# A change to a kernel

A Trainium2 kernel in raw Bass. Each change is traced through the code before it is run; then its result is given, and at the end why.

## The inputs

From the reference program:

~~~python
D_MODEL = 1024
BATCH = 1
SEQ = 256
DEPTH = 2
N_MIXERS = 2
N_POOL_GROUPS = 4
POOL_GROUP = D_MODEL // N_POOL_GROUPS
POOL_WINDOWS = (2, 4, 8, 16)
N_HEADS = 16
QK_NOPE = 64
QK_ROPE = 32
V_HEAD = 64
Q_LORA = D_MODEL // 4
KV_LORA = D_MODEL // 8
ROPE_THETA = 10000.0
D_FF = 11 * D_MODEL // 4
Q_BLOCK = 128
EPS = 1e-6
N_MOD = 9
N_POOL_LAYERS = (DEPTH + 1) // 2
N_MLA_LAYERS = DEPTH // 2
ATTN_SCALE = (QK_NOPE + QK_ROPE) ** -0.5
DEPTH_2 = 1
N_HEADS_A = 8
N_KV_HEADS_A = 2
HEAD_DIM_A = 64
IDX_HEADS = 8
IDX_DIM = 64
TOPK_MAX = 256
CONV_CH = 512
CONV_WIDTH = 31
N_MEM = 256
MEM_HEADS = 4
MEM_HEAD_DIM = 128
N_BRANCHES = 3
N_GROUPS = 4
EXPERTS_PER_GROUP = 8
N_EXPERTS = N_GROUPS * EXPERTS_PER_GROUP
TOP_K_INNER = 2
D_FF_EXPERT = 256
IN_COLS = sum(SPLIT_SIZES)
_drawn_inputs = setup_inputs
def setup_inputs(seed=0):
    out = dict(first_inputs(seed))
    for name, value in second_inputs(seed + 1).items():
        if name != "x":
            out[name + "_2"] = value
    return out
def setup_inputs(seed=0):
    import zlib
    import numpy as np
    out = dict(_drawn_inputs(seed))
    spreads = {}
    factors = {'pool_b': 2.883,
     'mla_q_norm': 4.269,
     'g_mix_2': 3.305,
     'b_gate_2': 8.0,
     'g_qa_2': 8.0,
     'g_ka_2': 8.0,
     'g_idx_k_2': 5.437,
     'conv_b_2': 8.0,
     'ln_g_2': 15.05,
     'ln_b_2': 37.712,
     'g_mem_2': 8.0,
     'g_qm_2': 8.0,
     'g_km_2': 8.0,
     'b_rg_2': 64.0,
     'b_re_2': 58.167,
     'g_ffn_2': 7.681}
    for name, (base, spread) in spreads.items():
        noise = np.random.default_rng([zlib.crc32(name.encode()), seed]).standard_normal(out[name].shape)
        drawn = base * np.exp(spread * noise) if base else spread * noise
        out[name] = __import__('jax').numpy.asarray(drawn.astype(out[name].dtype))
    for name, factor in factors.items():
        out[name] = (out[name] * factor).astype(out[name].dtype)
    return out
~~~

## The kernel

This version passes the check below. Parts that the changes do not touch are left out, as marked.

~~~python
from contextlib import ExitStack
import numpy as np
import concourse.bass as bass
from concourse import mybir
F32 = mybir.dt.float32
F32R = mybir.dt.float32r
I32 = mybir.dt.int32
AF = mybir.ActivationFunctionType
ALU = mybir.AluOpType
AX_X = mybir.AxisListType.X
P = 128
T = 2
S = 256
D = 1024
KD = D // P
# ... lines 16 to 18 left out
NRAW = 6
NUNIT = 6
NADA = 3
NFF = 11
# ... lines 23 to 34 left out
ADA_FIRST = [(0, 0), (0, 2), (0, 1), (0, 3)]
ADA_AT = {}
# ... lines 37 to 46 left out
    def put(self, *name):
        self.n += 1
        if name:
            self.same(*name)
        return 1
# ... lines 52 to 66 left out
class Engine:
    def __init__(self, e, sem, values, end):
        self.e, self.sem, self.values, self.end = e, sem, values, end
        self.top = {}
        self.unit_at = self.chunk_at = self.split_at = 0
        self.later, self.rate, self.after = Later(), 1.5, None
        self.holder = {}
    def wait_ge(self, sem, value):
        if value > self.top.get(sem.name, 0):
            self.e.wait_ge(sem, value)
            self.top[sem.name] = value
    def own(self):
        self.wait_ge(self.sem, self.values.n)
# ... lines 80 to 92 left out
    def add(self, step, name=None):
        self.steps.append([step, next(step), name])
# ... lines 95 to 110 left out
def plan(I):
    chunks, units = [], []
    def rows(key, w, k0, kk, c0, n, conv=True):
        v = w.rearrange("(k p) n -> p k n", p=P)[:, k0:k0 + kk, c0:c0 + n]
        chunks.append((key, [(v, 0)], kk, n, conv))
    def block(key, w, c0, n, K=KD):
        for k0 in range(0, K, 4):
            rows(key, w, k0, 4, c0, n)
    def wide(key, w, r0):
        v = w[r0:r0 + 256, :].rearrange("(k p) n -> p k n", p=P)
        chunks.append((key, [(v, 0)], 2, D, True))
# ... lines 122 to 139 stand in the diff
    chunks.append((("pw",), [(I["pool_w"][0].rearrange("g (k p) n -> p (g k) n", p=P), 0)], 8, 256, False))
    block(("kv",), I["w_mem_kv_2"][0], 512, 512)
    ffn(0, 1)
    ffn(1, 0)
    block(("mi",), I["mla_w_in"][0], 0, 416)
# ... lines 145 to 151 left out
    ffn(1, 1)
    for _, c0, n in PROJ:
# ... lines 154 to 163 left out
    for _ in range(2):
# ... lines 165 to 170 left out
    for m, (key, pieces, kk, n, conv) in enumerate(chunks):
        if conv:
            units += [(m, h, kk // 2, n) for h in range(2)]
    return chunks, units, main
def build(nc, I, out_ap):
    ctx = ExitStack()
    with ctx:
# ... lines 178 to 181 left out
        pe_done, act_done, dve_done = sem("pe_done"), sem("act_done"), sem("dve_done")
        tp, ta, tv = Values(), Values(), Values()
        PS = ctx.enter_context(nc.psum_tensor("banks", [P, 8, 512], F32))
        PB = [PS[:, i, :] for i in range(8)]
        raw = [sb(f"raw{i}", [P, CHUNK]) for i in range(NRAW)]
        uh = [sb(f"uh{i}", [P, UNIT], F32R) for i in range(NUNIT)]
        ul = [sb(f"ul{i}", [P, UNIT], F32R) for i in range(NUNIT)]
        ident = sb("ident", [P, P])
        x = sb("x", [P, T, D])
        hh = sb("hh", [P, KD, S], F32R)
        hl = sb("hl", [P, KD, S], F32R)
# ... lines 193 to 202 left out
        ngc = sb("ngc", [P, 96])
# ... lines 204 to 215 left out
        lh = lambda k, t: hh[:, k, t * P:(t + 1) * P]
        ll = lambda k, t: hl[:, k, t * P:(t + 1) * P]
# ... lines 218 to 299 left out
        dg = [v[:, t, h * P:(h + 1) * P] for v in (mask, score) for t in range(T) for h in range(2)]
# ... lines 301 to 320 left out
        for u, (m, h, kk, n) in enumerate(units):
            unit_of[m, h] = u
        ring = [sem(f"ring{i}") for i in range(NRAW)]
        ada_ring = [sem(f"ada_ring{i}") for i in range(NADA)]
        landed, fills = [], [0] * NRAW
# ... lines 326 to 328 left out
        def take_unit(eng, key):
            u = eng.unit_at
            m, h, kk, n = units[u]
            assert chunks[m][0][:len(key)] == key, (chunks[m][0], key)
            assert m == eng.chunk_at, (m, eng.chunk_at, key)
            eng.unit_at += 1
            eng.chunk_at += h
            return u, kk, n
        def take_raw(eng, key):
            m = eng.chunk_at
            k, pieces, kk, n, conv = chunks[m]
# ... lines 340 to 342 left out
        def stream(sp, lo, hi):
            for m in range(lo, hi):
                if m >= NRAW:
                    if chunks[m - NRAW][4]:
                        sp.wait_ge(dve_done, tv("lo", unit_of[m - NRAW, 1]))
                    else:
                        sp.wait_ge(pe_done, tp("raw", m - NRAW))
                key, pieces, kk, n, conv = chunks[m]
                slot = raw[m % NRAW][:, 0:kk * n].rearrange("p (k n) -> p k n", n=n)
                for v, c0 in pieces:
                    sp.e.dma_start(slot[:, :, c0:c0 + v.shape[-1]], v).then_inc(ring[m % NRAW], 16)
# ... lines 354 to 359 left out
        def split_high(act, upto):
            while may_split(act, upto):
                u = act.split_at
                m, h, kk, n = units[u]
                w, r = kk * n, u % NUNIT
                act.wait_ge(ring[m % NRAW], landed[m])
                if u >= NUNIT:
                    act.wait_ge(pe_done, tp("used", u - NUNIT))
                act.e.activation(uh[r][:, 0:w], raw[m % NRAW][:, h * w:(h + 1) * w], AF.Copy).then_inc(
                    act_done, ta.put("hi", u))
                act.split_at += 1
        def split_low(dve, upto):
            while may_split(dve, upto):
                u = dve.split_at
                m, h, kk, n = units[u]
                w, r = kk * n, u % NUNIT
                dve.wait_ge(act_done, ta("hi", u))
                dve.e.tensor_tensor(ul[r][:, 0:w], raw[m % NRAW][:, h * w:(h + 1) * w], uh[r][:, 0:w].bitcast(F32),
                                    ALU.subtract).then_inc(dve_done, tv.put("lo", u))
                dve.split_at += 1
        def units_act(act, key, K, mid=None, end=None, mid_k=None):
            k = 0
            while k < K:
                split_high(act, act.unit_at + NUNIT - 1)
                u, kk, n = take_unit(act, key)
# ... lines 385 to 394 left out
        def held_act(act, key, held, ahead=0):
            split_high(act, act.unit_at + held + ahead - 1)
            for _ in range(held):
                take_unit(act, key)
                act.unit_done()
        def held_dve(dve, key, held, ahead=0):
            split_low(dve, dve.unit_at + held + ahead - 1)
            for _ in range(held):
                take_unit(dve, key)
                dve.unit_done()
        def units_dve(dve, key, K, mid=None, mid_k=None):
            k = 0
            while k < K:
                split_low(dve, dve.unit_at + NUNIT - 1)
                u, kk, n = take_unit(dve, key)
# ... lines 410 to 417 left out
        def tile_products(pe, u, kk, n, k, t, lhi, llo, ready, banks, s0, s1, cols=None):
            r = u % NUNIT
            hi = uh[r][:, 0:kk * n].rearrange("p (k n) -> p k n", n=n)
            lo = ul[r][:, 0:kk * n].rearrange("p (k n) -> p k n", n=n)
            pe.wait_ge(dve_done, tv("lo", u))
            for j in range(kk):
                for c in range((n + 511) // 512) if cols is None else cols:
                    w = min(512, n - c * 512)
                    o = PB[banks[c]][:, 0:w]
                    a, b = lhi(k + j, t), llo(k + j, t)
                    wh, wl = hi[:, j, c * 512:c * 512 + w], lo[:, j, c * 512:c * 512 + w]
                    if k + j == s0:
                        pe.take(banks[c])
                    ready(k + j, t)
                    pe.e.matmul(o, a, wh, start=k + j == s0, stop=False)
                    pe.e.matmul(o, a, wl, start=False, stop=False)
                    mm = pe.e.matmul(o, b, wh, start=False, stop=k + j == s1)
            return mm
        def linear(pe, key, K, lhi, llo, ready, banks, first=True, last=True, mid=None, tiles=T, done=None,
                   by_tile=False, mid_k=None):
            k = 0
            while k < K:
                u, kk, n = take_unit(pe, key)
                if mid is not None and k >= (K // 2 if mid_k is None else mid_k):
                    mid()
                    mid = None
                for t in range(tiles):
                    mm = tile_products(pe, u, kk, n, k, t, lhi, llo, ready, banks[t], 0 if first else -1,
                                       K - 1 if last else -1)
                    if by_tile and k + kk == K and t < tiles - 1:
                        mm.then_inc(pe_done, tp.put(*done, t))
                mm.then_inc(pe_done, tp.put("used", u))
                k += kk
                if k == K and by_tile:
                    tp.same(*done, tiles - 1)
                elif k == K and done is not None:
                    tp.same(*done)
                pe.unit_done()
        def linear_by_tile(pe, key, held, k0, K, lhi, llo, ready, banks, begin=True, mid=None, done=None,
                           mid_at=None):
            got = [take_unit(pe, key) for _ in range(held)]
            for t in range(T):
                k = k0
                for i, (u, kk, n) in enumerate(got):
# ... lines 462 to 465 left out
                    if t == T - 1:
                        mm.then_inc(pe_done, tp.put("used", u))
                assert k == K
                if t < T - 1:
                    mm.then_inc(pe_done, tp.put(*done, t))
# ... lines 471 to 475 left out
        def loaded(name):
            if name not in L:
                L[name] = sem(f"load_{name}")
            return L[name]
        def keep_busy(pe, b, n):
            pe.take(b)
            pe.wait_ge(loaded("ident"), 16)
            pe.wait_ge(loaded("sum4"), 16)
            for _ in range(n):
                pe.e.matmul(PB[b][:, 0:P], ident[:, :], sum4[:, :], start=True, stop=True)
        def skip_raw(eng, key):
            take_raw(eng, key)
        def idle(*weights):
            for w in weights:
                yield w
        def ada_parts_pe(pe, a, b):
            i, j = a
            r = i * 18 + j
            got = [take_raw(pe, ("ada", i, j)) for _ in range(2)]
            pe.wait_ge(loaded("ident"), 16)
            pe.wait_ge(loaded("ada_b"), 16)
            pe.take(b)
            pe.e.matmul(PB[b][0:32, :], ident[0:36, r:r + 1].to_broadcast([36, 32]), adab[0:36, :],
                        start=True, stop=False)
            pe.wait_ge(act_done, ta("sc"))
            for k in range(KD):
                m, w = got[k // 4]
                g = (k + 1) % 4
                pe.wait_ge(ring[m % NRAW], landed[m])
                mm = pe.e.matmul(PB[b][32 * g:32 * g + 32, :], sc[:, k:k + 1].to_broadcast([P, 32]), w[:, k % 4, :],
                                 start=(k < 3), stop=(k >= 4))
                if k % 4 == 3:
                    mm.then_inc(pe_done, tp.put("raw", m))
            tp.same("ada_p", a)
            pe.frees(b, act_done, ta, "ada_c", a)
        def ada_skip(eng, a):
            for _ in range(2):
                skip_raw(eng, ("ada",) + a)
        def ada_copy_act(act, a, b, buf):
            act.wait_ge(pe_done, tp("ada_p", a))
            act.own()
            act.e.activation(buf, PB[b], AF.Copy).then_inc(act_done, ta.put("ada_c", a))
        def gate_piece(a):
            return (a[1] // 2) % 3 == 2
# ... lines 520 to 523 left out
        def ada_total_pe(pe, a, b, buf):
            pe.wait_ge(act_done, ta("ada_c", a))
            pe.wait_ge(loaded("sum4"), 16)
            pe.take(b)
            if gate_piece(a):
                mm = pe.e.matmul(PB[b], sum4[:, :], buf, start=True, stop=True)
            else:
                mm = ada_columns_pe(pe, b, buf, sum4[:, 0:1])
            mm.then_inc(pe_done, tp.put("ada_t", a))
            pe.frees(b, dve_done, tv, "ada_e", a)
        def ada_end_dve(dve, a, b):
            i, j = a
            s, kind, half = i * 3 + j // 6, (j // 2) % 3, j % 2
            dve.wait_ge(pe_done, tp("ada_t", a))
            if kind == 2:
                g = G[s % 3][:, half * 512:half * 512 + 512]
                dve.wait_ge(loaded(f"G{s}"), 16)
                dve.e.scalar_tensor_tensor(g, PB[b], 1.0, g, ALU.add, ALU.mult).then_inc(
                    dve_done, tv.put("ada_e", a))
                return
            dst, src = ab[:, s, 1 - kind, half * 4:half * 4 + 4], PB[b][:, 0:4]
            if kind == 0:
                dve.e.tensor_copy(dst, src).then_inc(dve_done, tv.put("ada_e", a))
                return
            gc_ = ngc[:, i * 48 + (s % 3) * 16 + half * 4:i * 48 + (s % 3) * 16 + half * 4 + 4]
            dve.e.scalar_tensor_tensor(dst, src, 1.0, gc_, ALU.add, ALU.mult).then_inc(dve_done, tv.put("ada_e", a))
        def total_step_pe(pe, w, a, b, buf):
            yield w
            ada_total_pe(pe, a, b, buf)
        def end_step_dve(dve, w, a, b):
            yield w
            ada_end_dve(dve, a, b)
# ... lines 556 to 560 left out
            v = I["ada_w"][i].rearrange("(k p) n -> p k n", p=P)[:, 4 * c:4 * c + 4, j * 512:(j + 1) * 512]
            pool.e.dma_start(ada_raw[m % NADA], v).then_inc(ada_ring[m % NADA], 16)
        def ada_loads_pool(pool, i, s):
            for b in range(NFF):
                if (i, s, b) in ADA_AT:
# ... lines 566 to 571 stand in the diff
            for k in range(KD):
                yield 0.75
                m = 2 * n + k // 4
                w = ada_raw[m % NADA][:, k % 4, :]
                dve.wait_ge(ada_ring[m % NADA], 16 * (m // NADA + 1))
# ... lines 577 to 588 left out
            dve.wait_ge(loaded("ident"), 16)
            dve.wait_ge(loaded("ada_b"), 16)
            dve.own()
            dve.e.scalar_tensor_tensor(buf[0:36, :], adab[0:36, :], ident[0:36, r:r + 1], buf[0:36, :], ALU.mult,
                                       ALU.add).then_inc(dve_done, tv.put("ada_s", a))
        def ada_sum_pe(pe, w, a, b):
            yield w
            pe.wait_ge(dve_done, tv("ada_s", a))
            pe.take(b)
            buf = acc[ADA_DVE.index(a) % 2]
            if gate_piece(a):
                mm = pe.e.matmul(PB[b], ones[:, :], buf, start=True, stop=True)
            else:
                mm = ada_columns_pe(pe, b, buf, ones[:, 0:1])
            mm.then_inc(pe_done, tp.put("ada_t", a))
            pe.frees(b, dve_done, tv, "ada_e", a)
# ... lines 605 to 607 left out
        def rstd_dve(dve, q, dst, ss, n, weight=1.0, o=0):
# ... lines 609 to 618 left out
            dve.e.scalar_tensor_tensor(dst, a, 1.5 * w, r, ALU.add, ALU.mult).then_inc(dve_done, tv.put("rstd", q))
        def rstd_act(act, q, ss, n, o=0):
            act.wait_ge(dve_done, tv("eps"))
            act.own()
            act.e.activation(st[:, 160 + o:160 + o + ss.shape[-1]], ss, AF.Sqrt, bias=eps_col(n)).then_inc(
                act_done, ta.put("root", q))
        def squares_act(act, dst, src, *name, junk=full[:, :, :].rearrange("p a b -> p (a b)")):
            act.own()
            act.e.activation(junk, src, AF.Square, accum_out=dst).then_inc(act_done, ta.put(*name))
        def diag_act(act, q, wait_x, **kw):
# ... lines 629 to 631 left out
            rstd_act(act, ("diag", q), st[:, 4:6], D)
        def diag_dve(dve, q):
            dve.wait_ge(act_done, ta("xsq", q, 1))
            rstd_dve(dve, ("diag", q), st[:, 6:8], st[:, 4:6], D)
            dve.own()
            for t in range(T):
                dve.e.tensor_scalar(dgx[t], ident[:, :], st[:, 6 + t:7 + t], None, ALU.mult).then_inc(
                    dve_done, tv.put("dg", q, t))
        def turn_pe(pe, q, K, src, ready, bk=(4, 5, 6, 7), diag=False, last=("tl",), by=None, groups=None):
            ready()
            pe.wait_ge(loaded("ident"), 16)
            for g in range(K // 2) if groups is None else groups:
                b = bk[g % len(bk)]
                pe.take(b)
                for k in range(2):
                    for t in range(T):
                        o = PB[b][:, k * S + t * P:k * S + (t + 1) * P]
                        if diag:
                            mm = pe.e.matmul(o, src(t, 2 * g + k), dgx[t], start=True, stop=True)
                        else:
                            mm = pe.e.transpose(o, src(t, 2 * g + k), ident[:, :])
                mm.then_inc(pe_done, tp.put("T", q, g))
                sem_, values = by or (dve_done, tv)
                pe.frees(b, sem_, values, last[0], q, g)
# ... lines 656 to 659 left out
        def plain_act(act, q, K, dst, bk=(4, 5, 6, 7), groups=None):
            for g in range(K // 2) if groups is None else groups:
                act.wait_ge(pe_done, tp("T", q, g))
                act.e.activation(dst[:, 2 * g:2 * g + 2, :], bank_parts(bk[g % len(bk)]), AF.Copy).then_inc(
                    act_done, ta.put("th", q, g))
        def plain_dve(dve, q, K, dst_h, dst_l, bk=(4, 5, 6, 7), groups=None):
            for g in range(K // 2) if groups is None else groups:
                dve.wait_ge(act_done, ta("th", q, g))
# ... lines 668 to 685 stand in the diff
                for k in range(2):
                    tf = dve.e.tensor_scalar(full_parts(g)[:, k, :], bank_parts(bk[g % len(bk)])[:, k, :], scale(2 * g + k),
# ... lines 688 to 695 stand in the diff
        def silu_table_act(act):
            act.e.activation(st[:, 259:260], sum4[:, 0:1], AF.Silu).then_inc(act_done, ta.put())
        TURN_BANKS = {2: (6, 7, 4, 5)}
        def turn_banks(s):
            return TURN_BANKS.get(s, (4, 5, 6, 7))
        def pre_pe(pe, s):
            pe.later.flush()
            if s:
                turn_pe(pe, s, KD, lambda t, k: x[:, t, k * P:(k + 1) * P],
                        lambda: pe.wait_ge(dve_done, tv("dg", s, 1)), bk=turn_banks(s), diag=True, last=("tf",))
        def pre_act(act, s):
            act.later.flush()
            if s:
# ... lines 709 to 715 stand in the diff
                v_dve(dve)
# ... lines 717 to 723 stand in the diff
            act.wait_ge(pe_done, tp(*name))
            squares_act(act, st[:, 4:5], ypsum2(0), "sq", s, 0)
            act.wait_ge(dve_done, tv("mul", s, 1))
            squares_act(act, st[:, 5:6], ypsum2(1), "sq", s, 1)
            rstd_act(act, ("post", s), st[:, 4:6], D)
# ... lines 729 to 742 left out
        def modulated(q):
            return lambda k: ab[:, q, 0, k:k + 1], lambda k: ab[:, q, 1, k:k + 1]
# ... lines 745 to 758 left out
        def edge_turn_pe(pe, q, t):
            pe.wait_ge(dve_done, tv("dg", q, t))
            for g in range(4):
# ... lines 762 to 767 left out
                pe.frees(b, dve_done, tv, "tf", q, t, g)
        def edge_ready(pe, q):
            return lambda k, t: pe.wait_ge(dve_done, tv("tl", q, t, k // 2))
        def edge_pe(pe, s, q, key, banks, done):
            keep_busy(pe, EDGE_BANKS[3], 16)
            edge_turn_pe(pe, q, 0)
            linear_by_tile(pe, key, 4, 0, KD, lh, ll, edge_ready(pe, q), banks,
                           mid=lambda: edge_turn_pe(pe, q, 1), mid_at=3, done=done)
        def edge_act(act, s, q, key, silu, more=True):
            def high(t, g):
                act.wait_ge(dve_done, tv("tf", q, t, g))
                act.e.activation(edge_columns(hh, t, g), edge_part(t, g), AF.Copy).then_inc(
# ... lines 780 to 804 left out
        def edge_dve(dve, s, q, key, weight, scale, bias, more=True):
            def scaled(t, g):
# ... lines 807 to 809 left out
                for k in (2 * g, 2 * g + 1):
                    dve.e.tensor_scalar(edge_part(t, g)[:, k % 2, :], PB[b][:, (k % 2) * P:(k % 2 + 1) * P], scale(k),
                                        bias(k), ALU.mult, ALU.add).then_inc(dve_done, tv.put())
# ... lines 813 to 821 left out
            def x_rstd(t):
                rstd_dve(dve, ("diag", q, t), st[:, 106 + t:107 + t], st[:, 104 + t:105 + t], D, o=2 + t)
                dve.own()
                dve.e.tensor_scalar(dgx[t], ident[:, :], st[:, 106 + t:107 + t], None, ALU.mult).then_inc(
# ... lines 826 to 859 left out
        def up_banks(b):
            return AB if b else (YB[0][0], YB[0][1])
        def ffn_pe(pe, q, nb, up, down, ready, between, tail=None, begun=False, edge=False):
# ... lines 863 to 871 left out
            def outp(b, mid=None):
                n = b % 2
                if edge and b == nb - 1:
                    linear_by_tile(pe, down(b), 2, 0, 2, lambda k, t: gT_h[n][:, k, t * P:(t + 1) * P],
                                   lambda k, t: gT_l[n][:, k, t * P:(t + 1) * P],
                                   lambda k, t: pe.wait_ge(dve_done, tv("gl", q, b)), YB, begin=False, done=("y", q))
                    return
                linear(pe, down(b), 2, lambda k, t: gT_h[n][:, k, t * P:(t + 1) * P],
                       lambda k, t: gT_l[n][:, k, t * P:(t + 1) * P],
                       lambda k, t: pe.wait_ge(dve_done, tv("gl", q, b)), YB, first=(b == 0), last=(b == nb - 1),
                       mid=mid, done=("out", q, b))
            for b in range(nb):
                hb = up_banks(b)
# ... lines 885 to 895 left out
        def ffn_act(act, q, nb, up, down, between, tail=None, begun=False, edge=False):
# ... lines 897 to 902 left out
            for b in range(nb):
# ... lines 904 to 908 left out
                for t in range(T):
                    if b == 0 and begun:
                        act.wait_ge(pe_done, tp("h", q, 0, t))
                    act.e.activation(sg[:, t, :], PB[up_banks(b)[t]][:, 0:256], AF.Silu).then_inc(
# ... lines 913 to 915 left out
                between(b)
            if tail is not None:
                tail()
            if edge:
                held_act(act, down(nb - 1), 2, 4)
            else:
                units_act(act, down(nb - 1), 2)
        def ffn_dve(dve, q, nb, up, down, between, combine=False, tail=None, begun=False, edge=False):
# ... lines 924 to 929 left out
            for b in range(nb):
                if b or not begun:
# ... lines 932 to 934 left out
                for t in range(T):
                    dve.wait_ge(act_done, ta("silu", q, b, t))
                    o, u = ug[b % 2][:, t, :], PB[up_banks(b)[t]][:, 256:512]
# ... lines 938 to 944 left out
                between(b)
            if tail is not None:
                tail()
            if edge:
                held_dve(dve, down(nb - 1), 2, 4)
            else:
                units_dve(dve, down(nb - 1), 2)
        def up_key(i, s):
            return lambda b: ("fi", i, s, b)
        def down_key(i, s):
            return lambda b: ("fo", i, s, b)
        def nothing(b):
            return None
        def sub_ffn_pe(pe, i, s, between=nothing, tail=None):
# ... lines 959 to 965 stand in the diff
            if q < 3:
                pre_pe(pe, q)
            else:
# ... lines 969 to 975 stand in the diff
                y_frees(pe, "x", 0, 0)
            pe.later.flush()
        def sub_ffn_act(act, i, s, between=nothing, tail=None):
# ... lines 979 to 985 stand in the diff
            if q < 3:
# ... lines 987 to 999 stand in the diff
            if q < 3:
# ... lines 1001 to 1007 stand in the diff
        def start_pe(pe):
            pe.wait_ge(loaded("ident"), 16)
            pe.wait_ge(loaded("c"), 16)
            pe.e.transpose(PB[7][:, 0:8], stk0, ident[0:8, 0:8]).then_inc(pe_done, tp.put("cT"))
            pe.wait_ge(loaded("norm_g"), 16)
# ... lines 1013 to 1062 stand in the diff
            act.wait_ge(loaded("mem"), 16)
            squares_act(act, st[:, 8:9], mrow[:, 0, :], junk=mem_junk)
            yield 0.5
            squares_act(act, st[:, 9:10], mrow[:, 1, :], "memsq", junk=mem_junk)
            yield 1.0
# ... lines 1068 to 1081 left out
        MEM_STEPS = (0.5, 0.5, 1.0, 0.7, 0.7)
        POOL_BANKS = (6, 7)
        def mem_turn_pe(pe):
            pe.later.flush()
            turn_pe(pe, "mem", KD, lambda t, k: mrow[:, t, k * P:(k + 1) * P],
                    lambda: pe.wait_ge(dve_done, tv("mem", 1)), bk=(4, 5, 7, 6), last=("tf",))
        def mem_turn_act(act):
            act.later.flush()
            scaled_act(act, "mem", KD, hh)
        def mem_turn_dve(dve):
            dve.later.flush()
            scaled_dve(dve, "mem", KD, hh, hl, lambda k: col("g_mem_2", k), lambda k: 0.0, bk=(4, 5, 7, 6))
        def kv_pe(pe):
            ready = parts_ready(pe, "mem")
            linear(pe, ("kv",), KD, lh, ll, ready, [[4], [5]], done=("k",))
            for t in range(T):
                pe.frees(4 + t, act_done, ta, "k", t)
            ada_parts_pe(pe, ADA_POOL[0], 6)
            turn_pe(pe, 1, KD, lambda t, k: x[:, t, k * P:(k + 1) * P], lambda: pe.wait_ge(dve_done, tv("dg", 1, 1)),
                    bk=(0, 1, 2, 3), diag=True, last=("tf",), by=(act_done, ta))
            ada_parts_pe(pe, ADA_POOL[1], 7)
            pool_w = take_raw(pe, ("pw",))
            linear(pe, ("kv",), 2, lh, ll, ready, [[4], [5]], last=False)
            pool_pe(pe, *pool_w)
            linear(pe, ("kv",), 6, lambda k, t: lh(k + 2, t), lambda k, t: ll(k + 2, t), lambda k, t: ready(k + 2, t),
                   [[4], [5]], first=False, done=("v",))
            for t in range(T):
                pe.frees(4 + t, act_done, ta, "v", t)
        def kv_act(act):
            act.wait_ge(dve_done, tv("tl", "mem", 3))
            post_act(act, 0, "out", 0, NFF - 1)
# ... lines 1113 to 1123 left out
            for g in range(4):
                act.wait_ge(pe_done, tp("T", 1, g))
                for k in range(2):
                    kk = 2 * g + k
                    act.e.activation(hp[:, kk, 8:264], bank_parts(g)[:, k, :], AF.Identity, bias=ab[:, 1, 1, kk:kk + 1],
                                     scale=ab[:, 1, 0, kk:kk + 1]).then_inc(act_done, ta.put())
# ... lines 1130 to 1183 left out
        def pool_scale_dve(dve, m, w, groups):
            dve.wait_ge(loaded("pool"), 64)
            dve.wait_ge(ring[m % NRAW], landed[m])
# ... lines 1187 to 1190 left out
        def pool_dve(dve):
            for g in range(4):
                src, n = hp[:, 2 * g:2 * g + 2, :], 272
                dve.wait_ge(act_done, ta("tf", 1, g))
                for i in range(g + 1):
                    sh = 1 << i
                    n -= sh
                    dst = (sA, sB)[i % 2]
                    dve.own()
                    dve.e.tensor_tensor(dst[:, :, 0:n], src[:, :, 0:n], src[:, :, sh:sh + n], ALU.add).then_inc(
# ... lines 1201 to 1301 left out
        def heads_act(act, A):
            q, hd = A.q, A.hd
            for h in range(A.nh + 3):
# ... lines 1305 to 1312 left out
                if 1 <= h <= A.nh:
# ... lines 1314 to 1318 left out
                    for t in range(T):
                        src = full[:, i, A.scores(t)] if A.masked else PB[AB[i]][:, A.scores(t)]
                        scale = A.scale if A.rows is None else A.rows(k)[:, t:t + 1]
                        act.e.activation(A.pr[i][:, A.scores(t)], src, AF.Exp, bias=A.m2[i][:, t:t + 1],
                                         scale=scale, accum_out=A.sums[:, 2 * k + t:2 * k + t + 1]).then_inc(
# ... lines 1324 to 1334 left out
        def heads_dve(dve, A, extra=None):
# ... lines 1336 to 1368 left out
            for t in range(T):
                for hb in range((A.nh * vd + 511) // 512):
                    dve.e.tensor_tensor(
                        A.o_row(t)[:, hb * n0:(hb + 1) * n0, :], PB[YB[t][hb]].rearrange("p (h d) -> p h d", d=vd),
                        rv[:, hb * n0:(hb + 1) * n0, t:t + 1].to_broadcast([P, n0, vd]), ALU.mult).then_inc(
# ... lines 1374 to 1386 left out
        def mla_pe(pe):
# ... lines 1388 to 1404 left out
            for n, nm in enumerate(("mla_w_uk", "mla_w_uv")):
                m, w = take_raw(pe, (nm,))
                pe.wait_ge(ring[m % NRAW], landed[m])
# ... lines 1408 to 1422 left out
            for c in range(3):
                for t in range(T):
                    b = QB[t][c]
                    pe.take(b)
                    for k in range(2):
                        m, w = wq[k]
                        pe.wait_ge(ring[m % NRAW], landed[m])
# ... lines 1430 to 1441 left out
            turn_pe(pe, "mo", KD, xn_part, lambda: pe.wait_ge(dve_done, tv("o", "mla", 1, 1)))
# ... lines 1443 to 1446 left out
        def mla_act(act):
# ... lines 1448 to 1455 left out
            for n, nm in enumerate(("mla_w_uk", "mla_w_uv")):
                skip_raw(act, (nm,))
                for c in range(2):
                    for t in range(T):
# ... lines 1460 to 1462 left out
                        if n == 0:
                            kc = act.e.activation(krv[:, t, 8 * c:8 * c + 8, 0:64],
                                                  src.rearrange("p (h d) -> p h d", d=64), AF.Copy,
                                                  scale=lat_root(t, 1))
# ... lines 1467 to 1474 left out
            for c in (0, 2):
                for t in range(T):
                    act.wait_ge(pe_done, tp("q", t, c))
                    act.e.activation(qr[:, t, c * 512:(c + 1) * 512], PB[QB[t][c]], AF.Copy,
                                     scale=lat_root(t, 0)).then_inc(act_done, ta.put("q", t, c))
# ... lines 1480 to 1640 left out
        def index_pe(pe):
            def turn(h):
                for t in range(T):
                    pe.wait_ge(dve_done, tv("rope", "ki" if h < 0 else "qi", 1))
                    pe.take(6)
                    mm = pe.e.transpose(PB[6][0:64, t * P:(t + 1) * P], QK[:, t, 11 + h if h >= 0 else 10, :], ident[:, :])
                mm.then_inc(pe_done, tp.put("ixT", h))
                pe.frees(6, act_done, ta, "ix", h)
# ... lines 1649 to 1665 left out
        def index_act(act):
# ... lines 1667 to 1672 left out
            def relu(h):
# ... lines 1674 to 1678 left out
                act.e.activation(pT6[h % 2][:, P:2 * S], PB[AB[h % 2]][:, P:2 * S], AF.Relu, scale=0.125).then_inc(
# ... lines 1680 to 1773 left out
        def gates_pe(pe, g, c, mid=None):
# ... lines 1775 to 1779 left out
            linear(pe, ("gt",), KD, lh, ll, edge_ready(pe, "mix"), [[b] for b in PAIRS[0]], first=False, mid=mid,
                   done=("gate", g, c), by_tile=True)
# ... lines 1782 to 1799 left out
        def branch_pe(pe, g, lhi, llo, ready, mids={}):
# ... lines 1801 to 1830 left out
        def mix_pe(pe):
# ... lines 1832 to 1899 left out
            linear(pe, ("wo",), KD, lh, ll, parts_ready(pe, "ga"), WO_BANKS, mid=lambda: ga_turn((2, 3), 1), mid_k=2,
                   done=("wo",))
# ... lines 1902 to 1904 left out
        def mix_act(act):
            def conv_turned():
                for k0, b in ((0, 5), (2, 6)):
                    act.wait_ge(pe_done, tp("uT", k0))
                    act.wait_ge(dve_done, tv("u0"))
                    act.e.activation(uT[:, k0:k0 + 2, 30:286], bank_parts(b), AF.Copy).then_inc(
# ... lines 1911 to 1970 left out
            for g in range(2):
                act.wait_ge(pe_done, tp("T", "ln", g))
                for k in range(2):
                    act.e.activation(full_parts(g)[:, k, :], bank_parts(4 + g)[:, k, :], AF.Silu,
                                     bias=col("ln_b_2", 2 * g + k), scale=col("ln_g_2", 2 * g + k)).then_inc(
# ... lines 1976 to 2082 left out
        def first_of(dve, dst, v, mx, n):
            dve.own()
            dve.e.tensor_tensor(dst, v, wide(mx, n), ALU.is_equal).then_inc(dve_done, tv.put())
            dve.own()
            dve.e.tensor_tensor(dst, dst, tie[:, 8 - n:8].unsqueeze(1).to_broadcast([P, T, n]), ALU.mult).then_inc(
                dve_done, tv.put())
            dve.own()
            dve.e.tensor_reduce(tmp1, dst, AX_X, ALU.max).then_inc(dve_done, tv.put())
            dve.own()
            dve.e.tensor_tensor(dst, dst, wide(tmp1, n), ALU.is_equal).then_inc(dve_done, tv.put())
# ... lines 2093 to 2341 left out
        def experts_pe(pe):
# ... lines 2343 to 2350 left out
            def outp(b):
                i, g = b % 2, b // 8
                bk = 2 * (g % 2)
                linear(pe, ("md", b), 2, lambda k, t: gT_h[i][:, k, 0:P], lambda k, t: gT_l[i][:, k, 0:P],
                       lambda k, t: pe.wait_ge(dve_done, tv("uel", b)), [[bk, bk + 1]], first=(b % 8 == 0),
                       last=(b % 8 == 7), tiles=1, done=("down", b))
# ... lines 2357 to 2459 left out
        def dense_pe(pe):
            dense_start(pe)
            turn_pe(pe, "dense", KD, xn_part, lambda: pe.wait_ge(dve_done, tv("gx", 1)))
# ... lines 2463 to 2478 left out
        def tensor(e):
            pe = Engine(e, pe_done, tp, main_units)
            start_pe(pe)
            sub_ffn_pe(pe, 0, 0, tail=lambda: mem_turn_pe(pe),
                       between=lambda b: pe.later.add(idle(*MEM_STEPS)) if b == 5 else None)
# ... lines 2484 to 2487 left out
            sub_ffn_pe(pe, 1, 1, between=lambda b: pe.later.add(idle(*NORM_STEPS["km"], *KM_STEPS)) if b == 5 else None)
# ... lines 2489 to 2494 left out
        def scalar(e):
# ... lines 2496 to 2500 left out
            sub_ffn_act(act, 0, 0, tail=lambda: mem_turn_act(act),
                        between=lambda b: act.later.add(mem_norm_act(act)) if b == 5 else None)
# ... lines 2503 to 2506 left out
            sub_ffn_act(act, 1, 1, between=lambda b: act.later.add(km_act(act)) if b == 5 else None)
# ... lines 2508 to 2512 left out
        def vector(e):
            dve = Engine(e, dve_done, tv, k_end)
            start_dve(dve)
            sub_ffn_dve(dve, 0, 0, tail=lambda: mem_turn_dve(dve),
                        between=lambda b: dve.later.add(mem_norm_dve(dve)) if b == 5 else None)
# ... lines 2518 to 2521 left out
            sub_ffn_dve(dve, 1, 1, between=lambda b: dve.later.add(km_dve(dve)) if b == 5 else None)
# ... lines 2523 to 2527 left out
        def gpsimd(e):
            pool = Engine(e, None, None, 0)
            def load(name, dst, src):
                pool.e.dma_start(dst, src).then_inc(loaded(name), 16)
            def gate_norm(s):
                load(f"G{s}", G[s % 3], I["norm_g"][s // 3, 2 * (s % 3) + 1:2 * (s % 3) + 2, :].to_broadcast([P, D]))
# ... lines 2534 to 2545 stand in the diff
                elif n == 4:
                    gate_norm(1)
            pool.wait_ge(dve_done, tv("cc"))
            gate_norm(2)
            pool.wait_ge(dve_done, tv("ada_e", ADA_DVE[9]))
# ... lines 2551 to 2568 left out
            pool.wait_ge(dve_done, tv("ada_e", ADA_AT[1, 1, 1]))
            for i, nm in enumerate(("g_qa_2", "g_ka_2", "g_idx_k_2")):
                load("gains", gqk[:, i:i + 1, :], I[nm].unsqueeze(0).to_broadcast([P, 1, 64]))
            for i, nm in enumerate(("g_qm_2", "g_km_2")):
# ... lines 2573 to 2590 left out
        def sync(e):
            sp = Engine(e, None, None, 0)
            sp.e.dma_start(stk0, I["c"].rearrange("a (k p) -> (a k) p", p=P)).then_inc(loaded("c"), 16)
            sp.e.dma_start(ident[:, :], I["ident_c"]).then_inc(loaded("ident"), 16)
# ... lines 2595 to 2664 left out
~~~

## The check

Each version is built for the chip and then run in the instruction-level simulator with its race detector on. The run must end, and the outputs must be finite and agree with the reference within bounds. A version can fail by a data race, a semaphore race, a deadlock, NaN or inf, wrong values, a read of memory that it has not written, or a refusal by the build. The simulator fills memory that was never written with NaN and refuses most reads of bytes that still belong to an earlier tile.

## Change 1, to the kernel above

~~~diff
--- before.py
+++ after.py
@@ -122,18 +122,20 @@
     def ada(i, j):
         for k0 in (0, 4):
             rows(("ada", i, j), I["ada_w"][i], k0, 4, j * 512, 512, conv=False)
-    def ffn(i, s):
+    def ffn(i, s, between=()):
         w = I["ffn_w_in"][i, s].rearrange("(k p) (g n) -> p k g n", p=P, g=2)
         for b in range(NFF):
             for k0 in (0, 4):
                 pieces = [(w[:, k0:k0 + 4, g, b * 256:(b + 1) * 256], g * 256) for g in (0, 1)]
                 chunks.append((("fi", i, s, b), pieces, 4, 512, True))
+                for a in between if (b, k0) == (0, 0) else ():
+                    ada(*a)
             if b:
                 wide(("fo", i, s, b - 1), I["ffn_w_out"][i, s], (b - 1) * 256)
         wide(("fo", i, s, NFF - 1), I["ffn_w_out"][i, s], (NFF - 1) * 256)
-    for a in ADA_FIRST:
+    for a in ADA_FIRST[:3]:
         ada(*a)
-    ffn(0, 0)
+    ffn(0, 0, ADA_FIRST[3:])
     block(("kv",), I["w_mem_kv_2"][0], 0, 512)
     for a in ADA_POOL:
         ada(*a)
@@ -566,6 +568,9 @@
                     for c in range(2):
                         ada_load_pool(pool, ADA_DVE.index(ADA_AT[i, s, b]), c)
         SUM_STEPS = (0.75,) * 9
+        FIRST_LATE = (3.0, 3.0)
+        def end_weight(a):
+            return 1.3 if gate_piece(a) else 0.5
         def ada_sums_dve(dve, a):
             n, r = ADA_DVE.index(a), a[0] * 18 + a[1]
             buf = acc[n % 2]
@@ -668,18 +673,17 @@
                 dve.e.tensor_tensor(dst_l[:, 2 * g:2 * g + 2, :], bank_parts(bk[g % len(bk)]),
                                     dst_h[:, 2 * g:2 * g + 2, :].bitcast(F32), ALU.subtract).then_inc(
                     dve_done, tv.put("tl", q, g))
-        def scaled_act(act, q, K, dst, groups=None):
+        def scaled_act(act, q, K, dst, groups=None, ahead=1):
             for g in range(K // 2) if groups is None else groups:
                 act.wait_ge(dve_done, tv("tf", q, g))
                 act.e.activation(dst[:, 2 * g:2 * g + 2, :], full_parts(g), AF.Copy).then_inc(
                     act_done, ta.put("th", q, g))
-                if groups != (0, 1):
-                    split_high(act, act.unit_at + g + 1)
+                split_high(act, act.unit_at + g + ahead)
         def low_dve(dve, q, g, dst_h, dst_l):
             dve.wait_ge(act_done, ta("th", q, g))
             dve.e.tensor_tensor(dst_l[:, 2 * g:2 * g + 2, :], full_parts(g), dst_h[:, 2 * g:2 * g + 2, :].bitcast(F32),
                                 ALU.subtract).then_inc(dve_done, tv.put("tl", q, g))
-        def scaled_dve(dve, q, K, dst_h, dst_l, scale, bias, bk=(4, 5, 6, 7), groups=None, ahead=True):
+        def scaled_dve(dve, q, K, dst_h, dst_l, scale, bias, bk=(4, 5, 6, 7), groups=None, ahead=0):
             for g in range(K // 2) if groups is None else groups:
                 dve.wait_ge(pe_done, tp("T", q, g))
                 dve.own()
@@ -688,8 +692,7 @@
                                              bias(2 * g + k), ALU.mult, ALU.add)
                     tf.then_inc(dve_done, tv.put())
                 tv.same("tf", q, g)
-                if ahead:
-                    split_low(dve, dve.unit_at + g)
+                split_low(dve, dve.unit_at + g + ahead)
                 low_dve(dve, q, g, dst_h, dst_l)
         def parts_ready(pe, q):
             return lambda k, t: pe.wait_ge(dve_done, tv("tl", q, k // 2))
@@ -709,7 +712,7 @@
                 diag_act(act, s, lambda t: act.wait_ge(dve_done, tv("x", s - 1, t)))
                 silu_table_act(act)
                 v_act(act)
-            scaled_act(act, s, KD, hh, groups=None if s else (2, 3))
+                scaled_act(act, s, KD, hh)
         def pre_dve(dve, s):
             dve.later.flush()
             if s:
@@ -717,7 +720,7 @@
                 diag_dve(dve, s)
                 dve.end = main_units
                 split_low(dve, dve.unit_at)
-            scaled_dve(dve, s, KD, hh, hl, *modulated(s), bk=turn_banks(s), groups=None if s else (2, 3))
+                scaled_dve(dve, s, KD, hh, hl, *modulated(s), bk=turn_banks(s))
         def post_act(act, s, *name):
             act.wait_ge(loaded("sum4"), 16)
             act.e.activation(st[:, 258:259], sum4[:, 0:1], AF.Sqrt).then_inc(act_done, ta.put())
@@ -959,7 +962,9 @@
             q = i * 3 + 2 * s
             def side(b):
                 if (i, s, b - 1) in ADA_AT:
-                    pe.later.add(ada_sum_pe(pe, 1.3, ADA_AT[i, s, b - 1], 7))
+                    pe.later.add(ada_sum_pe(pe, end_weight(ADA_AT[i, s, b - 1]), ADA_AT[i, s, b - 1], 7))
+                if (i, s, b) == (0, 0, 0):
+                    pe.later.add(idle(*FIRST_LATE))
                 if (i, s, b) in ADA_AT:
                     pe.later.add(idle(*SUM_STEPS))
                 between(b)
@@ -969,7 +974,7 @@
                 hb = up_banks(0)
                 edge_pe(pe, q - 1, q, up_key(i, s)(0), [[hb[0]], [hb[1]]], ("h", q, 0))
             ffn_pe(pe, q, NFF, up_key(i, s), down_key(i, s), edge_ready(pe, q) if q >= 3 else parts_ready(pe, q),
-                   side, tail, begun=q >= 3, edge=q > 0)
+                   side, tail, begun=q != 2, edge=q > 0)
             if q:
                 edge_frees(pe, q)
             else:
@@ -979,7 +984,9 @@
             q = i * 3 + 2 * s
             def side(b):
                 if (i, s, b - 1) in ADA_AT:
-                    act.later.add(idle(1.3))
+                    act.later.add(idle(end_weight(ADA_AT[i, s, b - 1])))
+                if (i, s, b) == (0, 0, 0):
+                    act.later.add(idle(*FIRST_LATE))
                 if (i, s, b) in ADA_AT:
                     act.later.add(idle(*SUM_STEPS))
                 between(b)
@@ -987,13 +994,15 @@
                 pre_act(act, q)
             else:
                 edge_act(act, q - 1, q, up_key(i, s)(0), silu=True)
-            ffn_act(act, q, NFF, up_key(i, s), down_key(i, s), side, tail, begun=q >= 3, edge=q > 0)
+            ffn_act(act, q, NFF, up_key(i, s), down_key(i, s), side, tail, begun=q != 2, edge=q > 0)
             act.later.flush()
         def sub_ffn_dve(dve, i, s, between=nothing, tail=None):
             q = i * 3 + 2 * s
             def side(b):
                 if (i, s, b - 1) in ADA_AT:
-                    dve.later.add(end_step_dve(dve, 1.3, ADA_AT[i, s, b - 1], 7))
+                    dve.later.add(end_step_dve(dve, end_weight(ADA_AT[i, s, b - 1]), ADA_AT[i, s, b - 1], 7))
+                if (i, s, b) == (0, 0, 0):
+                    dve.later.add(idle(*FIRST_LATE))
                 if (i, s, b) in ADA_AT:
                     dve.later.add(ada_sums_dve(dve, ADA_AT[i, s, b]))
                 between(b)
@@ -1001,7 +1010,7 @@
                 pre_dve(dve, q)
             else:
                 edge_dve(dve, q - 1, q, up_key(i, s)(0), 1.0 if q == 5 else 0.5, *modulated(q))
-            ffn_dve(dve, q, NFF, up_key(i, s), down_key(i, s), side, tail=tail, begun=q >= 3, edge=q > 0)
+            ffn_dve(dve, q, NFF, up_key(i, s), down_key(i, s), side, tail=tail, begun=q != 2, edge=q > 0)
             dve.later.flush()
         START_BUFS = [full[:, 0, :]] + wide_bufs
         x_junk = AR[:, XN_END + 2 * D:XN_END + 3 * D]
@@ -1013,50 +1022,81 @@
             pe.e.transpose(PB[6][:, 0:96], stk1, ident[0:96, 0:96])
             first = ADA_FIRST
             def total(n):
-                ada_total_pe(pe, first[n], n, START_BUFS[n])
-            ada_parts_pe(pe, first[0], 0)
+                ada_total_pe(pe, first[n], 2 + n % 2, START_BUFS[n])
+            def first_parts(u, kk, n, k, t):
+                return tile_products(pe, u, kk, n, k, t, lh, ll, ready, [hb[t]], 0, -1)
+            def turn(groups):
+                turn_pe(pe, 0, KD, lambda t, k: x[:, t, k * P:(k + 1) * P],
+                        lambda: pe.wait_ge(dve_done, tv("dg", 0, 1)), diag=True, last=("tf",), groups=groups)
+            hb, ready = up_banks(0), parts_ready(pe, 0)
+            ada_parts_pe(pe, first[0], 2)
             pe.wait_ge(loaded("small"), 16 * len(SMALL))
             pe.e.transpose(PB[6][:, 128:128 + NSMALL], stk2[0:NSMALL, :], ident[0:NSMALL, 0:NSMALL]).then_inc(
                 pe_done, tp.put("smallT"))
             pe.frees(6, dve_done, tv, "cc")
-            ada_parts_pe(pe, first[1], 1)
+            turn((0, 1))
             total(0)
-            turn_pe(pe, 0, KD, lambda t, k: x[:, t, k * P:(k + 1) * P], lambda: pe.wait_ge(dve_done, tv("dg", 0, 1)),
-                    diag=True, last=("tf",))
+            ada_parts_pe(pe, first[1], 3)
             total(1)
+            turn((2, 3))
             ada_parts_pe(pe, first[2], 2)
+            got = [take_unit(pe, up_key(0, 0)(0)) for _ in range(2)]
+            for t in range(T):
+                mm = first_parts(*got[0], 0, t)
+            mm.then_inc(pe_done, tp.put("used", got[0][0]))
+            total(2)
             ada_parts_pe(pe, first[3], 3)
-            total(2)
+            first_parts(*got[1], 2, 0)
             total(3)
-            keep_busy(pe, 0, 6)
+            first_parts(*got[1], 2, 1).then_inc(pe_done, tp.put("used", got[1][0]))
+            keep_busy(pe, 4, 6)
+            linear(pe, up_key(0, 0)(0), KD // 2, lambda k, t: lh(4 + k, t), lambda k, t: ll(4 + k, t),
+                   lambda k, t: ready(4 + k, t), [[b] for b in hb], first=False, done=("h", 0, 0), by_tile=True)
         def start_act(act):
             act.wait_ge(pe_done, tp("cT"))
             act.e.activation(sc[:, :], PB[7][:, 0:8], AF.Silu).then_inc(act_done, ta.put("sc"))
             diag_act(act, 0, lambda t: act.wait_ge(loaded(f"x{t}"), 16), junk=x_junk)
             act.wait_ge(loaded("sum4"), 16)
             silu_table_act(act)
-            for n, a in enumerate(ADA_FIRST):
-                ada_skip(act, a)
-                ada_copy_act(act, a, n, START_BUFS[n])
-                if n == 1:
-                    scaled_act(act, 0, KD, hh, groups=(0, 1))
-            split_high(act, 1)
+            def piece(n):
+                ada_skip(act, ADA_FIRST[n])
+                ada_copy_act(act, ADA_FIRST[n], 2 + n % 2, START_BUFS[n])
+            piece(0)
+            piece(1)
+            ada_skip(act, ADA_FIRST[2])
+            split_high(act, act.unit_at)
+            scaled_act(act, 0, KD, hh, groups=(0,))
+            scaled_act(act, 0, KD, hh, groups=(1,), ahead=0)
+            for _ in range(2):
+                take_unit(act, up_key(0, 0)(0))
+            ada_copy_act(act, ADA_FIRST[2], 2, START_BUFS[2])
+            piece(3)
+            split_high(act, act.unit_at)
+            scaled_act(act, 0, KD, hh, groups=(2, 3), ahead=-1)
+            held_act(act, up_key(0, 0)(0), 2, 4)
         def start_dve(dve):
             for n in EPS_OF:
                 dve.e.memset(eps_col(n), n * EPS).then_inc(dve_done, tv.put())
             tv.same("eps")
+            dve.wait_ge(loaded("ident"), 16)
+            diag_dve(dve, 0)
             dve.wait_ge(pe_done, tp("smallT"))
             dve.e.tensor_copy(ngc[:, :], PB[6][:, 0:96]).then_inc(dve_done, tv.put())
             dve.e.tensor_copy(cc[:, 0:NSMALL], PB[6][:, 128:128 + NSMALL]).then_inc(dve_done, tv.put("cc"))
             dve.e.memset(ones[:, :], 1.0).then_inc(dve_done, tv.put("ones"))
-            dve.wait_ge(loaded("ident"), 16)
-            diag_dve(dve, 0)
-            for n, a in enumerate(ADA_FIRST):
-                ada_skip(dve, a)
-                ada_end_dve(dve, a, n)
-                if n == 1:
-                    scaled_dve(dve, 0, KD, hh, hl, *modulated(0), groups=(0, 1), ahead=False)
-            split_low(dve, 1)
+            for n in range(3):
+                ada_skip(dve, ADA_FIRST[n])
+            dve.own()
+            for n in range(2):
+                ada_end_dve(dve, ADA_FIRST[n], 2 + n % 2)
+            scaled_dve(dve, 0, KD, hh, hl, *modulated(0), groups=(0, 1))
+            for _ in range(2):
+                take_unit(dve, up_key(0, 0)(0))
+            ada_skip(dve, ADA_FIRST[3])
+            for n in (2, 3):
+                ada_end_dve(dve, ADA_FIRST[n], 2 + n % 2)
+            scaled_dve(dve, 0, KD, hh, hl, *modulated(0), groups=(2, 3), ahead=-2)
+            held_dve(dve, up_key(0, 0)(0), 2, 2)
         mem_junk = spare_wide
         def mem_norm_act(act):
             yield 0.5
@@ -2534,12 +2574,12 @@
             for nm, rows in SMALL:
                 load("small", stk2[where[nm]:where[nm] + rows, :], I[nm].rearrange("a (k p) -> (a k) p", p=P))
             pool.wait_ge(act_done, ta("xsq", 0, 1))
-            pool.wait_ge(ring[10 % NRAW], landed[10])
+            pool.wait_ge(ring[12 % NRAW], landed[12])
             for n in range(10):
                 for c in range(2):
                     ada_load_pool(pool, n, c)
                 if n == 0:
-                    pool.wait_ge(pe_done, tp("h", 0, 0))
+                    pool.wait_ge(pe_done, tp("h", 0, 0, 1))
                     gate_norm(0)
                 elif n == 2:
                     load("mem", mrow, I["mem_2"][0].rearrange("(t p) n -> p t n", p=P))
~~~

### Trace

1. The diff, in order.
- `plan`: three ADA_FIRST pieces come before `ffn(0, 0)`, and the fourth goes between the two `fi` chunks of block 0.
- `FIRST_LATE` and `end_weight` are new pacing weights.
- `scaled_act` and `scaled_dve` take a numeric `ahead`, and every group may split units.
- `pre_act` and `pre_dve` do the scaling only for s > 0.
- The three `side` functions get new weights and one idle; `begun` becomes `q != 2`.
- `start_pe`, `start_act` and `start_dve` are interleaved with up-projection block 0. The ada pieces move to banks 2 and 3.
- Pool waits on chunk 12 and on `("h", 0, 0, 1)`.

2. Chunk numbers. first[0] is m=0,1, first[1] is 2,3, first[2] is 4,5. `fi` k0=0 is 6, first[3] is 7,8, and `fi` k0=4 is 9. Block 1 is 10,11 and `fo` 0 is 12. Units: chunk 6 gives 0,1; chunk 9 gives 2,3; 10 gives 4,5; 11 gives 6,7. Do the engines agree?
- PE: three `ada_parts_pe` reach chunk_at 6, two `take_unit` reach 7, first[3] reaches 9, and `linear` takes units 2,3 and ends at 10.
- ACT: two pieces and one skip reach 6, two units reach 7, `piece(3)` reaches 9, `held_act` reaches 10.
- DVE: three skips, two units, one skip, held 2, also 10.
The assertion `m == eng.chunk_at` holds on each.

3. Raw slots. m=6 refills slot 0 after `tp("raw", 0)`. m=7, 8, 9 wait for raw 1, 2, 3, and m=10, 11 for raw 4, 5. m=12 waits for `lo` of unit 1, and m=13 for raw 7. PE emits raw 0 to 5 in its first three pieces, before it needs chunk 7. Unit 0 needs chunk 6, which needs only raw 0. The ring closes without a cycle.

4. Banks 2 and 3. `ada_parts_pe(first[0], 2)` frees on `ada_c`. `total(0)` waits for that, takes bank 2, and frees on `ada_e` first[0]. first[2] takes bank 2 again after that `ada_e`, which DVE emits before its scaling. first[1] and first[3] follow the same pattern on bank 3. ACT and DVE use `2 + n % 2`, the same banks as PE. The up banks are `YB[0][0], YB[0][1]`; the YB definition is left out. The old start used banks 0 to 3 for pieces, and the move to 2 and 3 is consistent with YB[0] being 0,1. An open accumulation there is not cleared by pieces in other banks: the Trainium skill's PSUM page limits a start's clearing to its own 2 KiB bank.

5. Bank 7 and bank 6. Bank 7 first holds the c transpose. Can `turn((2, 3))` overwrite it before ACT reads it? The first `ada_parts_pe` has `pe.wait_ge(act_done, ta("sc"))`, so no. Bank 6 holds norm gains and small columns, and `pe.frees(6, dve_done, tv, "cc")` guards the later turn. DVE reaches `cc` after `diag_dve(0)`, which needs ACT's squares, and after `smallT`, which PE emits before `turn((0, 1))`. No cycle.

6. The modulation. Groups 0,1 use k=0..3, so half 0. ADA_FIRST[0] is j=0 (kind 0, half 0) and [1] is j=2 (kind 1, half 0). Both `ada_end_dve` calls precede `scaled_dve(groups=(0, 1))`, whose `dve.own()` makes `ab` visible. [2] and [3] are j=1 and j=3, half 1, and precede groups 2,3. `ngc` was written by DVE; the added `dve.own()` precedes its first read. This ordering matters, since the Trainium skill's VectorE page says program order on that engine, with its per-op DRAIN, does not make a same-engine read-after-write safe.

7. `full`. START_BUFS[0] is `full[:, 0, :]`, and `full_parts(0)` probably overlays it. DVE's wait on `ada_t` of first[0] follows PE's last read, so the scaled write is ordered. Group 2 rewrites a half after `low_dve` of group 0 waited for `th` 0; `own()` covers DVE's own read. The definitions of the other start buffers are left out. They are still read only before PE's `h`, which comes before any FFN gate write.

8. First half of the handshakes.
- ACT splits high unit 0 at `split_high(act, act.unit_at)` before waiting for `tf` 0. DVE emits `tf` 0, splits low unit 0, then waits for `th` 0.
- ACT emits `th` 0, then splits unit 1 (0+0+1). DVE at g=1 emits `tf` 1, then splits unit 1 (0+1+0), then waits for `th` 1.
- ACT with `ahead=0` at g=1 has nothing further to split, then takes two units.
PE's unit 0 needs `lo` 0 and `tl` 0, both available before `total(2)`. ACT's copy of first[2] waits for `ada_p`, emitted before unit 0's products. No cycle.

9. Second half. `piece(3)` needs first[3]'s products, which follow `total(2)`, whose copy ACT has already made. ACT splits unit 2; DVE g=2 splits up to 2+2-2=2 after `tf` 2. ACT after `th` 2 splits up to 3, and DVE g=3 splits up to 3 after `tf` 3. ACT g=3 reaches unit 4. `held_act(…, 2, 4)` reaches unit 7. Units 6 and 7 overwrite slots 0 and 1, waiting for `used` 0 and 1. PE emits `used` 1 after `total(3)`, which needs only copy 3, already done. DVE's held split ends at 5. This closes.

10. Accumulation. `first_parts` passes s0=0, s1=-1: start at k=0 per tile, no stop. k=2,3 accumulate. `linear` with `first=False` covers hh columns 4 to 7 through `4 + k`, with stop at local k=3. `by_tile` gives `("h",0,0,0)` and `("h",0,0,1)`, the names that ACT's `begun` branch waits for and that pool now uses. Each bank gets all eight k blocks once. `keep_busy(pe, 4, 6)` takes bank 4 after `tf` 0 and is outside the accumulators, unlike bank 0.

11. `begun=True` with `edge=False` at q=0. The printed branches `if b or not begun` on DVE and `if b == 0 and begun` on ACT fit the four units consumed in start. The corresponding PE lines are left out; q=3 and q=5 already use `begun` there, though together with `edge`.

12. Pacing. Each engine adds `FIRST_LATE` and the same `end_weight` in the same order, so steps shift equally. Backlog is emptied by `later.flush()` in the mem turn. `end_weight` closes over `gate_piece`, defined before any call. Accumulator reuse stays in order if Later runs first in, first out; its code is left out.

13. Pool. ring[0] at `landed[12]`: chunk 18 cannot be issued until chunk 12's units were split, and those wait for that same value. The wait has one meeting set. `gate_norm(0)` still waits until all start totals are read, since PE completes in order.

14. Sync queue. x must land before PE frees raw 2 now, since `turn((0, 1))` comes before first[1]. The order of x loads against stream is left out. Loading x early is enough, and no printed line shows otherwise.

15. Weighing. No printed line gives a fault. The riskiest new access is the open accumulation in the up banks while ada pieces run, closed by the move to banks 2 and 3 and by `pe.take`. The left-out `begun` lines and the sync order remain the risk. The forecast is that the check will be passed.

Verdict before the run: it passes the check (chance of passing: 83 in 100).

### Result

The version passed the check. It also gave the right result on a Trainium2 chip.

## Why change 1 passed

A near version failed with a data race:

~~~text
RaceCondition: Single-core race (core 0)
READ(ngc) without proper synchronization with prior op WRITE(ngc) which is DVE instruction #12, but this READ is only synchronized with DVE instructions through #11.
Prior Instruction I-13284 : DVE TensorCopy wait:S[pe_done]>=4 out=[dt.float32@ngc_set:[[96, 128], [1, 96]]] in=[dt.float32@banks_set+3072:[[4096, 128], [1, 96]]]  update:S[dve_done]++1
[cut]
~~~

From that version to this one:

~~~diff
--- before.py
+++ after.py
@@ -1087,4 +1087,5 @@
             for n in range(3):
                 ada_skip(dve, ADA_FIRST[n])
+            dve.own()
             for n in range(2):
                 ada_end_dve(dve, ADA_FIRST[n], 2 + n % 2)
~~~

The easiest place to break is the first read of `ngc`. `start_dve` used to copy `ngc` before `diag_dve(dve, 0)`, whose own-engine waits came between that copy and any use. The change runs `diag_dve` first, so those waits no longer cover the copy.

`ada_end_dve` for `ADA_FIRST[1]`, which is (0, 2) and so kind 1, reads `ngc` as `gc_`. Its only wait there is on `ada_t`. PE reaches that point having waited for `tv("dg", 0, 1)`, just before the copy. `turn((0, 1))` uses banks 4 and 5, so PE has not yet taken bank 6, whose release is tied to `cc`.

The near version lacks the `dve.own()` after the three `ada_skip` calls. Its message names the `ngc` copy as DVE instruction #12 and finds the read ordered only through #11, likely the second `dg` write. The restored `dve.own()` waits for all earlier DVE increments, the copy's among them. The rule comes from the message and from the Trainium skill's VectorE page: program order on that engine does not make a read after a write safe.

The trace in hindsight. The forecast was right. Step 6 decided it: it places the added `dve.own()` before the first read of `ngc` and gives the engine rule. It does not show why the `ada_t` wait would not cover the copy, and step 15 ranks the open accumulation in the up banks as riskiest, though the near run points at `ngc`. Chunk, unit and split counts in steps 2, 3, 8 and 9 recount correctly. Step 4 infers the up banks, and steps 7, 11, 12 and 14 rest partly on left-out lines (start buffers, PE's `begun` branch, `Later`, the sync order). The pass settles those doubts for the checker, and the chip run gave the right result.

To carry over. When same-engine blocks are reordered at start-up, check which own-engine wait used to stand between each write and its first read. Then check that the last write the remaining cross-engine wait implies is not an earlier one.
